# A change to a kernel

A Trainium2 kernel in raw Bass. Each change is traced through the code before it is run; then its result is given, and at the end why.

## The inputs

From the reference program:

~~~python
D_MODEL = 1024
BATCH = 1
SEQ = 512
DEPTH = 1
PLE_DIM = 256
D_MIX = D_MODEL
CONV_WIDTH = D_MIX // 2
CONV_HEADS = 8
POOL_WIDTH = D_MIX - CONV_WIDTH
POOL_WINDOWS = (2, 4, 8, 16)
POOL_GROUP = POOL_WIDTH // len(POOL_WINDOWS)
IN_PROJ_WIDTH = 3 * CONV_WIDTH + POOL_WIDTH
CONV_K = 3
PEER_HEADS = 8
PEER_QDIM = 256
PEER_HALF = PEER_QDIM // 2
N_KEYS = 128
N_EXPERTS = N_KEYS * N_KEYS
PEER_TOPK = 16
TOKEN_BLOCK = 128
EPS = 1e-6
DEPTH_2 = 2
CTX_LEN = 256
GRID_W = 64
N_MIXERS = 3
ROPE_BASE = 10000.0
BLOCK = 128
A_HEADS = 16
A_KV_HEADS = 4
A_GROUP = A_HEADS // A_KV_HEADS
A_HEAD_DIM = D_MODEL // A_HEADS
A_WIDTH = A_HEADS * A_HEAD_DIM
A_KV_WIDTH = A_KV_HEADS * A_HEAD_DIM
A_IN = 2 * A_WIDTH + 2 * A_KV_WIDTH
WINDOW = 128
B_HEADS = 16
B_NOPE = 64
B_ROPE = 32
B_V = 64
B_Q_LORA = D_MODEL // 2
B_KV_LORA = D_MODEL // 4
B_WIDTH = B_HEADS * B_V
B_IN = B_Q_LORA + B_KV_LORA + B_ROPE + B_WIDTH
C_INNER = 2 * D_MODEL
C_HEAD_DIM = 64
C_HEADS = C_INNER // C_HEAD_DIM
def setup_inputs(seed=0):
    out = dict(first_inputs(seed))
    for name, value in second_inputs(seed + 1).items():
        if name != "x":
            out[name + "_2"] = value
    return out
def setup_inputs(seed=0):
    import zlib
    import numpy as np
    out = dict(_drawn_inputs(seed))
    spreads = {}
    factors = {'g_ple': 7.696,
     'ctx_2': 3.675,
     'ada_b_2': 7.697,
     'norm_g_2': 8.0,
     'a_sink_2': 8.0,
     'b_q_norm_2': 8.0,
     'b_w_uq_2': 3.58,
     'b_kv_norm_2': 8.0}
    for name, (base, spread) in spreads.items():
        noise = np.random.default_rng([zlib.crc32(name.encode()), seed]).standard_normal(out[name].shape)
        drawn = base * np.exp(spread * noise) if base else spread * noise
        out[name] = __import__('jax').numpy.asarray(drawn.astype(out[name].dtype))
    for name, factor in factors.items():
        out[name] = (out[name] * factor).astype(out[name].dtype)
    return out
~~~

## The kernel

This version passes the check below. Parts that the changes do not touch are left out, as marked.

~~~python
import math
from collections import Counter
import numpy as np
import concourse.bass as bass
from concourse import mybir
from concourse.alu_op_type import AluOpType as ALU
F32 = mybir.dt.float32
F32R = mybir.dt.float32r
U32 = mybir.dt.uint32
AF = mybir.ActivationFunctionType
AX = mybir.AxisListType
P = 128
T = 512
NT = T // P
C = 256
TC = T + C
D = 1024
KC = D // P
# ... lines 19 to 29 left out
PICKED = P
# ... lines 31 to 37 left out
QUAD = 4
# ... lines 39 to 44 left out
UNITS = dict(w_in=16, w_o=8, w_q=16, up=KEYS, down=KEYS, ple=8, a_k=2, a_v=2, a_gate=8, a_q=8, a_out=8,
             b_kv=2, b_kr=1, b_q=4, b_gate=8, b_out=8)
# ... lines 47 to 50 left out
    at, out = 0, {}
# ... lines 52 to 55 left out
VEC, N_VEC = columns(VECTORS)
CON, N_CON = columns(CONSTANTS)
FIRST, N_UNITS = columns(UNITS)
def unit(name, n=0):
    return FIRST[name][0] + n
W_IN = [12, 13, 14, 15, 4, 8, 5, 9, 6, 10, 7, 11, 0, 1, 2, 3]
MIX_ORDER = [4, 5, 6, 7, 0, 1, 2, 3]
NORMS = {"mix": (KC, T, 0), "ffn": (KC, T, 4), "ple": (KC, T, 0), "a_ctx": (KC, C, 3), "a_x": (KC, T, 2),
# ... lines 64 to 70 stand in the diff
SQUARES += [(name, c) for c in range(6) for name in ("b_ctx", "b_x")]
SQUARES += [(name, c) for name in ("b_ctx", "b_x") for c in (6, 7)]
SQUARES += [("b_ckv_x", 0), ("b_ckv_x", 1), ("b_ckv_ctx", 0), ("b_ckv_ctx", 1)] + [("b_cq", c) for c in range(4)]
# ... lines 74 to 84 left out
    def tick(self, name, key, by=1):
        assert (name, key) not in self.value, (name, key)
        self.count[name] += by
        self.value[name, key] = self.count[name]
        return self.sem(name), by
    def at(self, name, key):
        value = self.known[name, key] if self.known else 1
        return self.sem(name), value
def write(nc, d, known):
    s = Signals(nc, known)
    tick, at = s.tick, s.at
    nc.alloc_sbuf_tensor("fence", [P, 92 * T], F32)
# ... lines 97 to 126 left out
    gathered = nc.alloc_sbuf_tensor("gathered", [P, T], F32)[:, :]
    fin_gain = nc.alloc_sbuf_tensor("fin_gain", [P, KC], F32)
    small = nc.alloc_sbuf_tensor("small", [P, 16, 8], F32)
    psum = nc.alloc_psum_tensor("psum", [P, 8 * T], F32)
    bank = [psum[:, b * T:(b + 1) * T] for b in range(8)]
    def V(name, col=0):
        first = VEC[name][0] + col
        return vec[:, first:first + 1]
    def K(name, rows=slice(0, P)):
        first, n = CON[name]
# ... lines 137 to 184 left out
    qr = [columns_at(8 * T + c * TC, TC) for c in range(5)] + [columns_at(72 * T + c * TC, TC) for c in range(2)] + [
        columns_at(88 * T, TC)]
    prob = [columns_at(first * T, 641) for first in (36, 38, 46, 90)]
    local_t = [[area(48, 4 * 3 * P), area(54, 4 * 3 * P)], [area(25, 4 * 3 * P), area(60, 4 * 3 * P)]]
    far_t = [[area(51, 2, TC), area(57, 2, TC)], [area(28, 2, TC), area(68, 2, TC)]]
    mask_r = rounded("mask_rounded", 24, T)
    SC = [psum[:, 0:2 * T], psum[:, 2 * T:4 * T]]
    PT = psum[:, 4 * T:6 * T]
    A_PT = [bank[4], bank[5]]
# ... lines 194 to 205 left out
    b_probt = [[area(first + 3 * half, TC // P, 2 * P) for half in range(2)] for first in (64, 10)]
    rope_rows = (slice(64, P), slice(0, 64))
    plain_rows = (slice(0, 64), slice(64, P))
# ... lines 209 to 215 stand in the diff
    def square_read(name, c):
        if name in GATHERED and c < KC - 1:
            return "gathered", (name, max(c, 1))
        return "norm_sum", (name, c)
    norm_src = {"mix": h, "ffn": h, "ple": h, "final": h, "a_x": h, "b_x": h, "out": h, "a_ctx": ctx, "b_ctx": ctx,
                "b_cq": cq, "b_ckv_x": ckv[:, :, 0:T], "b_ckv_ctx": ckv[:, :, T:TC]}
    norm_dst = norm_src | {"mix": xn, "ffn": xn, "ple": xn, "out": xn, "a_ctx": hc, "b_ctx": hc}
    def normed_at(name, c):
        return xn_a[:, c % 4, :] if name in ("a_x", "b_x") else norm_dst[name][:, c, :]
    def gain_of(name, c):
        of = {"mix": "g_mix", "ffn": "g_ffn", "ple": "g_ple", "final": "g_final", "out": "final_g", "b_cq": "q_norm",
# ... lines 227 to 229 left out
        if name == "a_x":
# ... lines 231 to 233 left out
    def shift_of(name, c):
        if name in ("mix", "ffn", "ple"):
            return None
        layer, j = "ab".index(name[0]), int(name.endswith("ctx"))
        return ada[:, layer, 0, c, j:j + 1]
    def norm_parts(name):
        return (ch, cl) if name.endswith("ctx") else (xh, xl)
    A_JOBS, B_JOBS = 16 * (TC // P), 16 * NT
    PROBS = 3
    def a_job(j):
        i, rest = divmod(j, 2 * (TC // P))
        return i, rest % 2, rest // 2
    def b_job(j):
# ... lines 247 to 253 stand in the diff
        return min(QUADS, n * QUADS // (KEYS - UNDER_ROUTER - LAST_UPS))
    ADA_AT = {}
    for name, n in [("w_in", n) for n in range(16)] + [("w_o", n) for n in range(8)] + [
            ("w_q", n // 3 * 2 + n % 3 // 2) for n in range(24)]:
        ADA_AT.setdefault(unit(name, n), []).append(len([j for js in ADA_AT.values() for j in js]))
# ... lines 259 to 293 left out
    def a_tiles(t):
        if t >= NT:
            return T, [4, 5]
        k0, k1 = max(0, t - 1), min(NT, t + 2)
        return T - (k1 - k0) * P, list(range(k0, k1)) + [4, 5]
    def tensor(PE):
# ... lines 300 to 309 left out
        def norm_sums(name):
            chunks = NORMS[name][0]
            for c in range(chunks):
                PE.wait_ge(*at("squared", (name, c)))
                sum_up(name, square(name, c), c == 0, c == chunks - 1).then_inc(*tick("norm_sum", (name, c)))
        def gathered_sums(name):
            chunks, width, _ = NORMS[name]
            PE.wait_ge(*at("gathered", (name, chunks - 2)))
            sum_up(name, sums[name][:, 0:width], True, False)
            PE.wait_ge(*at("squared", (name, chunks - 1)))
            sum_up(name, square(name, chunks - 1), False, True).then_inc(*tick("norm_sum", (name, chunks - 1)))
        def spread(name):
            part = NORMS[name][1] // 4
            if name == "mix":
                PE.wait_ge(*at("filled", "first"))
# ... lines 325 to 329 left out
        def chunk(u, b, k, parts, start, stop):
            w = u % 2
            if parts is not None:
                PE.wait_ge(*at("low", (parts, k)))
# ... lines 334 to 347 left out
        def dense(u, b, rh, rl, n, m, parts, ks, done, order=range(KC)):
            out, w = bank[b][0:m, 0:n], u % 2
            for k in order[:ks]:
                if parts is not None:
                    PE.wait_ge(*at("low", (parts, k)))
# ... lines 353 to 366 left out
        def on_context(u, b, m=P, parts=None):
            w = u % 2
            PE.wait_ge(*at("weights", u))
            for k in range(KC):
                if parts is not None:
                    PE.wait_ge(*at("low", (parts, k)))
# ... lines 373 to 416 left out
        for half in range(2):
# ... lines 418 to 421 left out
        def up_unit(i):
            if i >= 4:
                PE.wait_ge(*at("gelued", i - 4))
            elif i == 0:
                PE.wait_ge(*at("normed", ("ffn", KC - 1)))
# ... lines 427 to 494 left out
        norm_sums("ple")
# ... lines 496 to 500 left out
        spread("ple")
        on_x_pair(unit("ple"), (0, 1), "ple")
        for n in range(2, KC):
# ... lines 504 to 510 stand in the diff
        def rope(key, dst, b, rows, rot):
            PE.matmul(bank[b][0:rows, 0:T], rot, dst[0:rows, 0:T], start=True, stop=True).then_inc(
                *tick("rotated", key))
        on_context(unit("a_k"), 0, parts="a_ctx")
        PE.wait_ge(*at("gathered", ("a_x", KC - 2)))
        sum_up("a_x", sums["a_x"], True, False)
        PE.wait_ge(*at("gathered", ("final", KC - 2)))
        sum_up("a_x", sums["final"], False, False)
        sum_up("final", sums["final"], True, False)
        PE.wait_ge(*at("squared", ("a_x", KC - 1)))
        sum_up("a_x", square("a_x", KC - 1), False, False)
        PE.wait_ge(*at("squared", ("final", KC - 1)))
        sum_up("a_x", square("final", KC - 1), False, True).then_inc(*tick("norm_sum", ("a_x", KC - 1)))
        sum_up("final", square("final", KC - 1), False, True).then_inc(*tick("norm_sum", ("final", KC - 1)))
# ... lines 525 to 534 left out
        PE.wait_ge(*at("rooted", "final"))
        on_context(unit("a_v", 1), 3)
        PE.wait_ge(*at("roped", ("k", 0)))
# ... lines 538 to 550 left out
        for n in range(KC):
# ... lines 552 to 558 left out
            elif n == 2:
                PE.wait_ge(*at("vt", 1))
            elif n == 3:
                PE.wait_ge(*at("roped", ("k", 1)))
# ... lines 563 to 565 left out
        def q_rope(i):
            PE.wait_ge(*at("qr", i))
            rope(("q", i), qr[i], 2 * (i % 4), P, K("rot_a"))
        for i in range(8):
            if i < 4:
                PE.wait_ge(*at("a_silu", 4 + i))
                PE.wait_ge(*at("a_gate_ctx", 4 + i))
            else:
                PE.wait_ge(*at("roped", ("q", i - 4)))
# ... lines 575 to 581 stand in the diff
            lo, tiles = a_tiles(t)
            both = [(SC[half], slice(64 * half, 64 * half + 64)) for half in range(2)]
# ... lines 584 to 592 stand in the diff
            if t < NT:
                first = tiles[0]
                for sc, rows in both:
# ... lines 596 to 601 stand in the diff
                        cut = mask_r[:, 0:3 * P].rearrange("p (n c) -> p n c", c=P)[:, 0:3:2, :]
                    elif sides == [2]:
                        out, cut = sc[:, T - P:T], mask_r[:, 2 * P:3 * P]
                    else:
                        out, cut = sc[:, lo:lo + P], mask_r[:, 0:P]
# ... lines 607 to 620 stand in the diff
            PE.wait_ge(*at("normed", (key, j)))
            if j:
                PE.wait_ge(*at("prob_t", (key, j - 1)))
# ... lines 624 to 626 left out
        def a_weigh(i, piece):
            if piece == 0:
                for half in range(2):
                    PE.wait_ge(*at("prob_t", ("a", 12 * i + 6 + half)))
                if i:
                    PE.wait_ge(*at("a_gated", (i - 1, 1)))
            elif piece == 6:
                for half in range(2):
                    PE.wait_ge(*at("prob_t", ("a", 12 * i + 10 + half)))
                PE.wait_ge(*at("a_gated", (i, 0)))
            for half in range(2):
                kv = 2 * (i % 2) + half
                rows = slice(64 * half, 64 * half + 64)
                local, far = local_t[i % 2][half], far_t[i % 2][half]
                if piece < 2 or piece >= 6:
                    j = piece % 2
                    v = vt[:, 4 + j, kv * 64:(kv + 1) * 64]
                    if piece < 2:
                        last = PE.matmul(bank[6][rows, :], v, far[:, j, 0:T], start=j == 0, stop=False)
                    else:
                        last = PE.matmul(bank[6][rows, 0:C], v, far[:, j, T:TC], start=j == 0, stop=j == 1)
                else:
                    j = piece - 2
                    t0, t1 = max(0, j - 1), min(NT, j + 2)
                    cols = local[:, j * 3 * P + (t0 - j + 1) * P:j * 3 * P + (t1 - j + 1) * P]
                    last = PE.matmul(bank[6][rows, t0 * P:t1 * P], vt[:, j, kv * 64:(kv + 1) * 64], cols, start=False,
                                     stop=j == 3)
# ... lines 654 to 659 stand in the diff
                a_scores(j + 2)
            back, pieces = A_PIECES.get(t, (0, ()))
            if i >= back:
# ... lines 663 to 669 stand in the diff
            if n >= 3:
                PE.wait_ge(*at("a_out", n - 3))
            elif n < 2:
                PE.wait_ge(*at("exped", ("a", A_JOBS - 2 + n)))
            else:
                PE.wait_ge(*at("prob_t", ("a", A_JOBS - 1)))
# ... lines 676 to 680 left out
        for k in range(KC):
            if k == KC // 2:
                gathered_sums("b_ctx")
            chunk(unit("a_out", 6), 0, k, None, k == 0, k == KC - 1)
        spread("b_ctx")
# ... lines 686 to 707 left out
        for n in range(KC):
            if n < 4:
                PE.wait_ge(*at("cq", n))
            elif n == 4:
                PE.wait_ge(*at("roped", ("kr", 1)))
# ... lines 713 to 729 left out
        def project(pair, step):
            w = pair % 2
            if step == 0:
                PE.wait_ge(*at(f"pair{w}_loaded", pair))
                if pair:
                    PE.wait_ge(*at("qh", (pair - 1, 1)))
                    PE.wait_ge(*at("roped", ("qh", pair - 1, 1)))
# ... lines 737 to 747 left out
            else:
                i = step - 2
                if i:
                    PE.wait_ge(*at("qh", (pair, 0)))
                    PE.wait_ge(*at("roped", ("qh", pair, 0)))
# ... lines 753 to 757 left out
        def b_scores(j):
# ... lines 759 to 765 left out
            if t == 0:
                PE.wait_ge(*at("qh", (pair, half)))
                PE.wait_ge(*at("roped", ("qh", pair, half)))
# ... lines 769 to 771 left out
        def b_weigh(pair, two, piece):
            if piece == 0:
                PE.wait_ge(*at("prob_t", ("b", 8 * pair + 4 * two + 3)))
# ... lines 775 to 797 left out
        for piece in range(6):
            b_weigh(7, 1, piece)
        for n in range(KC):
# ... lines 801 to 803 left out
            elif n == 0:
                PE.wait_ge(*at("exped", ("b", B_JOBS - 1)))
                PE.wait_ge(*at("prob_t", ("b", B_JOBS - 1)))
# ... lines 807 to 811 left out
    def scalar(ACT):
        ACT.wait_ge(*at("filled", "eps"))
        def high_weights(u):
            if u >= N_UNITS:
                return
            ACT.wait_ge(*at(f"slot{u % RING}_loaded", u))
            if u >= 2:
                ACT.wait_ge(*at("unit", u - 2))
            ACT.activation(wh[u % 2], slots[u % RING], AF.Copy).then_inc(*tick("weights_high", u))
# ... lines 821 to 827 left out
        def root(name):
            chunks, width, b = NORMS[name]
            ACT.wait_ge(*at("norm_sum", (name, chunks - 1)))
# ... lines 831 to 836 left out
        def highs(name):
            for c in range(NORMS[name][0]):
                high = norm_parts(name)[0][:, c, :]
                ACT.wait_ge(*at("normed", (name, c)))
                if shift_of(name, c) is None:
                    ACT.activation(high, normed_at(name, c), AF.Copy).then_inc(*tick("high", (name, c)))
                else:
                    ACT.activation(high, normed_at(name, c), AF.Identity, bias=shift_of(name, c)).then_inc(
# ... lines 845 to 847 left out
        def high_part(name, k, src, high):
            ACT.activation(high, src, AF.Copy).then_inc(*tick("high", (name, k)))
# ... lines 850 to 858 left out
        for n in range(16):
# ... lines 860 to 865 left out
            if n % 2 == 0 and n < 12:
                ACT.wait_ge(*at("unit", u))
                ACT.activation(up[:, n, PAD:PAD + T] if n < 4 else z[:, (n - 4) // 2, :], bank[n % 4], AF.Copy).then_inc(
                    *tick(*taken(n)))
            if n % 2 == 0 and 6 <= n <= 12:
                c = (n - 6) // 2
                ACT.wait_ge(*at("z", c))
                ACT.activation(mix[:, c, :], z[:, c, :], AF.Copy, scale=V("conv_w", 4 + c)).then_inc(*tick("conv0", c))
        for g in range(4):
            ACT.wait_ge(*at("pool_sum", g))
            ACT.activation(mix[:, 4 + g, :], bank[4 + g], AF.Copy, scale=V("pool_scale", g)).then_inc(
# ... lines 877 to 893 left out
        for n in range(16):
# ... lines 895 to 897 left out
            if n % 2 == 0:
                ACT.wait_ge(*at("unit", u))
                ACT.activation(q[:, n, :], bank[n % 4], AF.Copy).then_inc(*tick("q_a", n))
# ... lines 901 to 925 left out
        for half in range(2):
            ACT.wait_ge(*at("x_turned", half))
            ACT.activation(x_rows[0:PICKED, half * T:(half + 1) * T], bank[6 + half][0:PICKED, :], AF.Copy).then_inc(
# ... lines 929 to 944 left out
        def stage_gates(i):
# ... lines 946 to 949 left out
            ACT.activation(stage[half % 2][:, :, where * QUAD:(where + 1) * QUAD],
                           bank[i % 4].rearrange("p (j k) -> p k j", j=QUAD), AF.Copy).then_inc(*tick("staged", i))
# ... lines 952 to 959 left out
        for a in range(3):
            ACT.wait_ge(*at("turned", a))
            ACT.activation(entry[a][:, PICKED:T], bank[a][:, PICKED:T], AF.Copy).then_inc(*tick("entered", a))
# ... lines 963 to 972 left out
        def hidden_high(e):
# ... lines 974 to 976 left out
            ACT.activation(hh[:, e % DOWN_RING, :], hidden[:, e % HID_RING, :], AF.Copy).then_inc(
# ... lines 978 to 988 left out
        for c in range(KC):
            ACT.wait_ge(*at("peer_added", c))
            square_chunk("ple", c)
        high_weights(unit("ple", 1))
        root("ple")
        highs("ple")
        def square_final(c):
            ACT.wait_ge(*at("ple_added", c))
            square_chunk("a_x", c)
# ... lines 998 to 1009 stand in the diff
                    square_chunk("a_ctx", c)
            elif n == 2:
                root("a_ctx")
                square_final(0)
                square_final(1)
            elif n == 3:
                highs("a_ctx")
# ... lines 1017 to 1020 left out
        high_weights(unit("a_k", 1))
        root("a_x")
        root("final")
        highs("a_x")
        for p in range(2):
# ... lines 1026 to 1029 left out
            ACT.activation(kt[:, p, 0:T], bank[(1, 5)[p]], AF.Copy).then_inc(*tick("kt", p))
        for p in range(2):
# ... lines 1032 to 1034 left out
            ACT.activation(v_rows[p][:, 0:T], bank[(2, 0)[p]], AF.Copy).then_inc(*tick("v_rows", p))
        def v_evict(p):
            ACT.wait_ge(*at("v_turned", p))
            ACT.activation(vt[:, :, p * P:(p + 1) * P], PT[:, 0:TC].rearrange("p (t v) -> p t v", v=P), AF.Copy).then_inc(
# ... lines 1039 to 1053 left out
        for i in range(8):
            u = unit("a_q", i)
            high_weights(u + 1)
# ... lines 1057 to 1059 left out
            ACT.activation(qr[i][:, 0:T], bank[2 * (i % 4)], AF.Copy, scale=A_SCALE).then_inc(*tick("qr", i))
        ACT.activation(mask_r[:, 3 * P:4 * P], K("ident"), AF.Copy)
        ACT.activation(mask_r[:, 0:3 * P], K("mask"), AF.Copy).then_inc(*tick("mask_r", 0))
# ... lines 1063 to 1068 left out
                           accum_out=sm[:, 2:3]).then_inc(*tick("exped", (key, j)))
        def a_exponents(j):
            exponents("a", j, prob, a_tiles(a_job(j)[2])[0], SINK + 1, j // 2 * 2 - 4)
        def a_turn(j):
# ... lines 1073 to 1079 stand in the diff
                    ACT.wait_ge(*at("weighed", ("a", i - 2, 1)))
            if near:
                first = tiles[0] * 2 * P + (t + 1) * P
                where = local[:, first:first + near * 2 * P].rearrange("p (n c) -> p n c", c=2 * P)[:, :, 0:P]
                ACT.activation(where, pt[:, 0:near * P].rearrange("p (n c) -> p n c", c=P), AF.Copy)
            there = far[:, :, t * P:(t + 1) * P]
            if near < 3:
                last = ACT.activation(there, pt[:, near * P:(near + 2) * P].rearrange("p (n c) -> p n c", c=P), AF.Copy)
            else:
                ACT.activation(there[:, 0, :], pt[:, 3 * P:4 * P], AF.Copy)
                last = ACT.activation(there[:, 1, :], bank[7][:, half * P:(half + 1) * P], AF.Copy)
            last.then_inc(*tick("prob_t", ("a", j)))
        a_exponents(0)
        a_exponents(1)
# ... lines 1094 to 1105 left out
        for n in range(6):
            high_weights(unit("a_out", n) + 1)
            if n:
                ACT.wait_ge(*at("a_out", n - 1))
                square_chunk("b_ctx", n - 1)
                square_chunk("b_x", n - 1)
        high_weights(unit("a_out", 7))
        ACT.wait_ge(*at("a_out", 5))
        square_chunk("b_ctx", 5)
        square_chunk("b_x", 5)
        for c in (6, 7):
# ... lines 1117 to 1129 stand in the diff
            u = unit("b_kv", n)
            if n:
                high_weights(u + 1)
            ACT.wait_ge(*at("unit", u))
            ACT.activation(ckv[:, n, 0:T], bank[(0, 4)[n]], AF.Copy).then_inc(*tick("ckv", n))
        u = unit("b_kr")
        high_weights(u + 1)
# ... lines 1137 to 1140 left out
        for i in range(2):
            ACT.activation(kh[0][:, i, 0:T], bank[2], AF.Copy).then_inc(*tick("kr_x", i))
        for n in range(4):
            u = unit("b_q", n)
            high_weights(u + 1)
            ACT.wait_ge(*at("unit", u))
            ACT.activation(cq[:, n, :], bank[B_BANKS[n]], AF.Copy).then_inc(*tick("cq", n))
# ... lines 1148 to 1170 left out
        for n in range(2 * (TC // P)):
            t, half = divmod(n, 2)
            ACT.wait_ge(*at("v_up", n))
            ACT.activation(vp[:, t, half * T:(half + 1) * T], bank[B_BANKS[n % 8]], AF.Copy).then_inc(*tick("vp", n))
        def project(pair, step):
            k, q = kh[pair % 2], qh[pair % 2]
            if step < 2:
# ... lines 1178 to 1182 left out
                ACT.activation(k[64:P, 1, cols], bank[7][64:P, 0:n], AF.Copy).then_inc(*tick("k_head", (pair, step)))
# ... lines 1184 to 1190 left out
        def b_turn(j):
# ... lines 1192 to 1195 left out
            ACT.activation(b_probt[t // 2][half][:, :, t % 2 * P:(t % 2 + 1) * P],
                           PT[:, 0:TC].rearrange("p (n c) -> p n c", c=P), AF.Copy).then_inc(*tick("prob_t", ("b", j)))
# ... lines 1198 to 1221 left out
    def vector(DVE):
        DVE.wait_ge(*at("vec_loaded", 0))
        def low_weights(u):
            if u >= N_UNITS:
                return
            DVE.wait_ge(*at("weights_high", u))
            DVE.tensor_tensor(wl[u % 2], slots[u % RING], wh[u % 2].bitcast(F32), ALU.subtract).then_inc(
                *tick("weights", u))
        def invert(name):
            width = NORMS[name][1]
            one = inverse[name][:, 0:width // 4 if name in SPREAD else width]
            DVE.wait_ge(*at("rooted", name))
            DVE.reciprocal(one, one).then_inc(*tick("rstd", name))
            if name in SPREAD:
                DVE.wait_ge(*at("spread", name))
            else:
                DVE.wait_ge(*at("rstd", name))
        def normalise_chunk(name, c):
            by = bank[SPREAD[name]] if name in SPREAD else inverse[name]
# ... lines 1241 to 1261 stand in the diff
        def step(key, inst):
            inst.then_inc(*tick("step", key))
            DVE.wait_ge(*at("step", key))
# ... lines 1265 to 1274 left out
        low_weights(unit("w_in"))
        low_weights(unit("w_in", 1))
        norm("mix")
        DVE.wait_ge(*at("cond", 0))
        for n in range(16):
# ... lines 1280 to 1291 left out
            elif n >= 8 and n % 2 == 0:
# ... lines 1293 to 1297 left out
                DVE.scalar_tensor_tensor(y[:, 0:T - 1], z[:, c, 1:T], V("conv_w", 8 + c), y[:, 0:T - 1],
                                         ALU.mult, ALU.add).then_inc(*tick("conv2", c))
# ... lines 1300 to 1308 left out
        for n in range(8):
# ... lines 1310 to 1313 left out
            DVE.tensor_tensor(h[:, n, :], bank[n % 4], h[:, n, :], ALU.add).then_inc(*tick("mixed_in", n))
# ... lines 1315 to 1326 left out
        def finish_gates(job):
# ... lines 1328 to 1332 left out
            DVE.tensor_tensor(gate[:, t, cols].rearrange("p (n k) -> p n k", k=TOPK), e,
                              tot.rearrange("p (t o) -> p t o", o=1).to_broadcast([P, NT, TOPK]), ALU.mult).then_inc(
                                  *tick("gated", job))
            DVE.wait_ge(*at("gated", job))
        def route(job):
# ... lines 1338 to 1387 left out
            DVE.tensor_tensor(ex[job % 2], top, top[:, :, 0:1].to_broadcast([P, NT, TOPK]), ALU.subtract).then_inc(
# ... lines 1389 to 1405 left out
        def use_row(j):
# ... lines 1407 to 1426 left out
            else:
                DVE.wait_ge(*at("row_used", ROWS.index(("v", entry - 1))))
                DVE.scalar_tensor_tensor(row_acc, one, weight_of, row_acc, ALU.mult, ALU.add).then_inc(
# ... lines 1430 to 1438 left out
        def one_hots(i):
            b = i % 4
            first = PICKED + i * QUAD
# ... lines 1442 to 1466 left out
        def hidden_low(e):
            DVE.wait_ge(*at("weighted", e))
            DVE.wait_ge(*at("hidden_high", e))
            DVE.tensor_tensor(hl[:, e % DOWN_RING, :], hidden[:, e % HID_RING, :],
                              hh[:, e % DOWN_RING, :].bitcast(F32), ALU.subtract).then_inc(*tick("hidden_low", e))
# ... lines 1472 to 1481 left out
        for n in range(KC):
            DVE.wait_ge(*at("summed_down", n))
            DVE.tensor_tensor(h[:, n, :], bank[n], h[:, n, :], ALU.add).then_inc(*tick("peer_added", n))
        DVE.wait_ge(*at("ada_used", (47, 1)))
        biased = ada_v.rearrange("p (a j) -> p a j", j=2)
        step("biased", DVE.tensor_tensor(biased, biased, ada_b.rearrange("p (a o) -> p a o", o=1).to_broadcast([P, 48, 2]),
                                         ALU.add))
        ng = vec[:, VEC["norm_g"][0]:VEC["norm_g"][0] + 16].rearrange("p (l c) -> p l c", c=KC)
        for j in range(2):
            for layer in range(2):
                gain = ada[:, layer, 1, :, j]
                DVE.scalar_tensor_tensor(gain, gain, 1.0, ng[:, layer, :], ALU.add, ALU.mult).then_inc(
                    *tick("gains", (j, layer)))
        DVE.wait_ge(*at("gains", (0, 0)))
        first = VEC["g_final"][0]
        step("fin_gain", DVE.tensor_tensor(fin_gain[:, :], ada[:, 0, 1, :, 0], vec[:, first:first + KC], ALU.mult))
        sinks = vec[:, VEC["sink"][0]:VEC["sink"][0] + 16]
        DVE.wait_ge(*at("peer_added", 7))
# ... lines 1500 to 1514 stand in the diff
        def rope(key, dst, b, rows, cos, sin, rotated=None):
            DVE.wait_ge(*at("rotated", rotated or key))
            DVE.tensor_tensor(tmp[rows, 0:T], bank[b][rows, 0:T], sin, ALU.mult).then_inc(*tick("rope_sin", key))
            step(("rope_cos", key), DVE.tensor_tensor(dst[rows, 0:T], dst[rows, 0:T], cos, ALU.mult))
            DVE.tensor_tensor(dst[rows, 0:T], dst[rows, 0:T], tmp[rows, 0:T], ALU.add).then_inc(*tick("roped", key))
            DVE.wait_ge(*at("roped", key))
        def context_sum(u, b, dst, rows=slice(0, P)):
            DVE.wait_ge(*at("unit_ctx", u))
            return DVE.tensor_reduce(dst, bank[b][rows, :].rearrange("p (a c) -> p c a", a=2), AX.X, ALU.add)
        def a_rope(key, dst, b):
            rope(key, dst, b, slice(0, P), K("cos_a"), K("sin_a"))
        for p in range(2):
            context_sum(unit("a_k", p), (0, 4)[p], kt[:, p, T:TC]).then_inc(*tick("kt_ctx", p))
        low_weights(unit("a_v", 0))
        a_rope(("k", 0), kt[:, 0, :], 6)
        low_weights(unit("a_v", 1))
        context_sum(unit("a_v", 0), 7, v_rows[0][:, T:TC]).then_inc(*tick("v_rows_ctx", 0))
        a_rope(("k", 1), kt[:, 1, :], 6)
        low_weights(unit("a_gate"))
        context_sum(unit("a_v", 1), 3, v_rows[1][:, T:TC]).then_inc(*tick("v_rows_ctx", 1))
        invert("final")
        for n in range(KC):
            u = unit("a_gate", n)
            low_weights(u + 1)
            normalise_chunk("final", n)
            context_sum(u, 2 * (n % 4) + 1, a_go[:, n, T:TC]).then_inc(*tick("a_gate_ctx", n))
        for i in range(8):
            u = unit("a_q", i)
            low_weights(u + 1)
            if i:
                a_rope(("q", i - 1), qr[i - 1], 2 * ((i - 1) % 4))
# ... lines 1546 to 1552 stand in the diff
            DVE.wait_ge(*at("scored", (key, j if scored is None else scored)))
            if sink is not None:
                step(("sunk", j), DVE.tensor_copy(sc[:, SINK:SINK + 1], sinks[:, sink:sink + 1]))
# ... lines 1556 to 1560 left out
            DVE.tensor_scalar(pr[:, 0:n], pr[:, 0:n], sm[:, 3:4], None, ALU.mult).then_inc(*tick("normed", (key, j)))
        def a_maxima(j):
            i, half, t = a_job(j)
            maxima("a", j, a_tiles(t)[0], SINK + 1, (i // 2) * 4 + 2 * (i % 2) + half if t == 0 else None,
                   j // 2 * 2)
        def a_normalise(j):
            normalise("a", j, prob, TC - a_tiles(a_job(j)[2])[0])
        def a_gates(i, part):
            chunk = (i % 2) * 4 + i // 2
            where, n = (slice(0, T), T) if part == 0 else (slice(T, TC), C)
            go = a_go[:, chunk, where]
            DVE.wait_ge(*at("weighed", ("a", i, part)))
# ... lines 1573 to 1584 stand in the diff
        a_gates(7, 0)
        a_gates(7, 1)
        DVE.wait_ge(*at("a_gated", (7, 1)))
        for k in range(KC):
            low_part("a_go_ctx", k, a_go[:, k, T:TC], ch[:, k, :], cl[:, k, :])
        for k in range(KC):
            low_part("a_go_x", k, a_go[:, k, 0:T], xh[:, k, :], xl[:, k, :])
        def context_out(n, b):
            gain = ada[:, 0, 2, n, 1:2]
            DVE.wait_ge(*at("unit_ctx", unit("a_out", n)))
            step(("a_ctx_out", n), DVE.scalar_tensor_tensor(ctx[:, n, :], bank[b][:, 0:C], gain, ctx[:, n, :],
                                                            ALU.mult, ALU.add))
            DVE.scalar_tensor_tensor(ctx[:, n, :], bank[b][:, C:2 * C], gain, ctx[:, n, :],
                                     ALU.mult, ALU.add).then_inc(*tick("a_ctx_out", n))
        def x_out(n, b):
            DVE.wait_ge(*at("unit", unit("a_out", n)))
            DVE.scalar_tensor_tensor(h[:, n, :], bank[b], ada[:, 0, 2, n, 0:1], h[:, n, :], ALU.mult, ALU.add).then_inc(
                *tick("a_out", n))
        for n in range(6):
            low_weights(unit("a_out", n) + 1)
            context_out(n, 2 * (n % 3) + 1)
            x_out(n, 2 * (n % 3))
        low_weights(unit("a_out", 7))
        context_out(6, 1)
# ... lines 1609 to 1616 stand in the diff
        norm("b_x")
        for n in range(2):
            context_sum(unit("b_kv", n), (1, 5)[n], ckv[:, n, T:TC]).then_inc(*tick("ckv_ctx", n))
        low_weights(unit("b_kr"))
        u = unit("b_kr")
        low_weights(u + 1)
        for i in range(2):
            context_sum(u, 3, kh[0][:, i, T:TC]).then_inc(*tick("kr_ctx", i))
        low_weights(unit("b_q", 1))
# ... lines 1626 to 1674 left out
        for n in range(KC):
# ... lines 1676 to 1678 left out
            DVE.scalar_tensor_tensor(h[:, n, :], bank[b], ada[:, 1, 2, n, 0:1], h[:, n, :], ALU.mult, ALU.add).then_inc(
# ... lines 1680 to 1682 left out
    def gpsimd(POOL):
# ... lines 1684 to 1690 left out
        last.then_inc(*tick("filled", "first"))
        POOL.wait_ge(*at("filled", "first"))
        def gather(name, c):
            total = sums[name][:, 0:NORMS[name][1]]
            if c == 0:
                return
            if c == 1:
                POOL.wait_ge(*at("squared", (name, 0)))
            else:
                POOL.wait_ge(*at("gathered", (name, c - 1)))
            POOL.wait_ge(*at("squared", (name, c)))
            POOL.tensor_tensor(total, square(name, 0) if c == 1 else total, square(name, c), ALU.add).then_inc(
                *tick("gathered", (name, c)))
# ... lines 1704 to 1707 left out
        for g, w in enumerate(POOL_WINDOWS):
            POOL.wait_ge(*at(*taken(g)))
            src, span, have = up[:, g, :], 1, T + 2 * PAD
            while span < w:
                dst = win[int(math.log2(span)) % 2]
                have -= span
                POOL.tensor_tensor(dst[:, 0:have], src[:, 0:have], src[:, span:span + have], ALU.add).then_inc(
# ... lines 1715 to 1721 left out
            POOL.tensor_tensor(pooled[:, g, :], pooled[:, g, :], up[:, g, PAD:PAD + T], ALU.subtract).then_inc(
# ... lines 1723 to 1733 left out
        for i in range(UNDER_ROUTER + 1):
            u = unit("up", i) + 1
            POOL.wait_ge(*at("weights_high", u))
            POOL.tensor_tensor(wl[u % 2], slots[u % RING], wh[u % 2].bitcast(F32), ALU.subtract).then_inc(
# ... lines 1738 to 1741 left out
                fetch_row(i - JOB_UNIT[2] - 1)
            for row in FETCH_AT.get(i, []):
                fetch_row(row + ROW_RING)
# ... lines 1745 to 1750 stand in the diff
        for c in range(6):
            gather("b_ctx", c)
            gather("b_x", c)
        gather("b_ctx", 6)
        gather("b_x", 6)
        for c in range(KC - 1):
            gather("out", c)
    def sync(SP):
        def load_unit(u):
            if RING <= u < N_UNITS:
                SP.wait_ge(*low_done(u - RING))
            if unit("down") <= u < unit("ple"):
# ... lines 1763 to 1865 left out
    for half in range(2):
# ... lines 1867 to 1873 left out
        at = CON[name][0]
# ... lines 1875 to 1888 left out
    both = np.concatenate([signed, cos, cos, signed]).astype(np.float32)
# ... lines 1890 to 1933 left out
    con, inv_count, both = constants()
# ... lines 1935 to 1956 left out
~~~

## The check

Each version is built for the chip and then run in the instruction-level simulator with its race detector on. The run must end, and the outputs must be finite and agree with the reference within bounds. A version can fail by a data race, a semaphore race, a deadlock, NaN or inf, wrong values, a read of memory that it has not written, or a refusal by the build. The simulator fills memory that was never written with NaN and refuses most reads of bytes that still belong to an earlier tile.

## Change 1, to the kernel above

~~~diff
--- before.py
+++ after.py
@@ -64,7 +64,7 @@
          "final": (KC, T, 3), "b_ctx": (KC, C, 7), "b_x": (KC, T, 6), "b_ckv_x": (2, T, 4), "b_ckv_ctx": (2, C, 3),
          "b_cq": (4, T, 2), "out": (KC, T, 1)}
 SPLIT_NORMS = ("mix", "ffn", "ple", "a_x", "a_ctx", "b_x", "b_ctx")
-GATHERED = ("ffn", "a_x", "final", "b_x", "b_ctx", "out")
+GATHERED = ("ffn", "a_ctx", "a_x", "final", "b_x", "b_ctx", "out")
 SPREAD = {"mix": 4, "ffn": 4, "ple": 2, "a_x": 2, "b_x": 6, "b_ctx": 7, "out": 1}
 SQUARES = [(name, c) for name in ("mix", "ffn", "ple", "a_ctx") for c in range(KC)]
 SQUARES += [(name, c) for c in range(KC) for name in ("a_x", "final")]
@@ -209,7 +209,7 @@
     xn_a = area(11, 4, T)
     rstd_2 = area(91, T)
     gathered_2 = area(10, T)
-    sums = {name: gathered_2 if name in ("final", "b_ctx") else gathered for name in GATHERED}
+    sums = {name: gathered_2 if name in ("a_ctx", "final", "b_ctx") else gathered for name in GATHERED}
     inverse = {name: rstd_2 if name in ("a_ctx", "final", "b_ctx", "b_ckv_ctx") else rstd for name in NORMS}
     def square(name, c):
         return squares[SQUARES.index((name, c)) % SQUARE_RING][:, 0:NORMS[name][1]]
@@ -247,7 +247,7 @@
         pair, rest = divmod(j, 2 * NT)
         return pair, rest % 2, rest // 2
     B_BANKS = [6, 7, 1, 5, 0, 4, 3, 2]
-    A_PIECES = {5: (0, (0, 1)), 0: (1, (2, 3)), 1: (1, (4, 5)), 2: (1, (6, 7))}
+    A_PIECES = {0: (1, (0, 1)), 1: (1, (2, 3)), 2: (1, (4, 5)), 4: (1, (6, 7))}
     B_PIECES = [0, 2, 2, 2]
     STEP_AT = {0: 0, 1: 1, 2: 2, 4: 3}
     def quads_before(n):
@@ -504,7 +504,7 @@
             PE.wait_ge(*at("sigmoid", n - 2))
             on_x(unit("ple", n), n % 2)
             if n == 2:
-                norm_sums("a_ctx")
+                gathered_sums("a_ctx")
             if n >= 4:
                 PE.wait_ge(*at("ple_gated", n - 4))
                 embed(n)
@@ -575,7 +575,6 @@
             on_both(unit("a_q", i), 2 * (i % 4), 2 * (i % 4) + 1)
             if i:
                 q_rope(i - 1)
-        q_rope(7)
         def a_scores(j):
             i, _, t = a_job(j)
             p = i % 2
@@ -584,9 +583,10 @@
             if j:
                 PE.wait_ge(*at("exped", ("a", j - 2)))
                 PE.wait_ge(*at("exped", ("a", j - 1)))
-            else:
-                PE.wait_ge(*at("mask_r", 0))
-                for n in range(8):
+            if t == 0:
+                PE.wait_ge(*at("roped", ("q", i)))
+            if j == 0:
+                for n in (4, 5):
                     PE.wait_ge(*at("roped", ("q", n)))
             for sc, rows in both:
                 last = PE.matmul(sc[:, T:TC], qr[i][rows, t * P:(t + 1) * P], kt[rows, p, T:TC], start=True, stop=True)
@@ -596,6 +596,8 @@
                     PE.matmul(sc[:, lo:T], qr[i][rows, t * P:(t + 1) * P], kt[rows, p, first * P:(tiles[-3] + 1) * P],
                               start=True, stop=False)
                 sides = [0] * (t > 0) + [2] * (t < NT - 1)
+                if j == 0:
+                    PE.wait_ge(*at("mask_r", 0))
                 for sc, rows in both:
                     if len(sides) == 2:
                         out = sc[:, lo:T].rearrange("p (n c) -> p n c", c=P)[:, 0:3:2, :]
@@ -607,14 +609,21 @@
                     last = PE.matmul(out, mask_r[:, 3 * P:4 * P], cut, start=False, stop=True)
             last.then_inc(*tick("scored", ("a", j)))
         def a_turn(j):
-            n = len(a_tiles(a_job(j)[2])[1])
-            if j:
+            t = a_job(j)[2]
+            n = len(a_tiles(t)[1])
+            if j and t <= NT:
                 PE.wait_ge(*at("prob_t", ("a", j - 2)))
                 PE.wait_ge(*at("prob_t", ("a", j - 1)))
+            elif j == 0:
+                PE.wait_ge(*at("roped", ("q", 6)))
+                PE.wait_ge(*at("roped", ("q", 7)))
             for half in range(2):
                 PE.wait_ge(*at("normed", ("a", j + half)))
                 for b in range(n):
-                    out = A_PT[half][:, b * P:(b + 1) * P] if b < 4 else bank[7][:, half * P:(half + 1) * P]
+                    if t > NT:
+                        out = bank[7][:, (2 * half + b) * P:(2 * half + b + 1) * P]
+                    else:
+                        out = A_PT[half][:, b * P:(b + 1) * P] if b < 4 else bank[7][:, half * P:(half + 1) * P]
                     last = PE.transpose(out, prob[(j + half) % 4][:, b * P:(b + 1) * P], K("ident"))
             last.then_inc(*tick("prob_turned", ("a", j)))
         def turn(key, j, probs, n):
@@ -654,6 +663,7 @@
             if piece in (5, 7):
                 last.then_inc(*tick("weighed", ("a", i, piece // 7)))
         a_scores(0)
+        q_rope(7)
         for j in range(0, A_JOBS, 2):
             i, _, t = a_job(j)
             if j + 2 < A_JOBS:
@@ -663,7 +673,7 @@
                 for piece in pieces:
                     a_weigh(i - back, piece)
             a_turn(j)
-        for piece in range(2, 8):
+        for piece in range(8):
             a_weigh(7, piece)
         PE.wait_ge(*at("a_gated", (7, 1)))
         for n in range(6):
@@ -998,12 +1008,12 @@
             square_chunk("final", c)
         for n in range(KC):
             u = unit("ple", n)
-            if n:
-                high_weights(u + 1)
             if n >= 2:
                 ACT.wait_ge(*at("ple_added", n - 2))
             ACT.wait_ge(*at("unit", u))
             ACT.activation(sig[n % 2], bank[n % 2], AF.Sigmoid).then_inc(*tick("sigmoid", n))
+            if n < KC - 1:
+                high_weights(u + 2)
             if n == 1:
                 ACT.wait_ge(*at("ctx_loaded", 0))
                 for c in range(KC):
@@ -1073,7 +1083,8 @@
             i, half, t = a_job(j)
             lo, tiles = a_tiles(t)
             near = len(tiles) - 2
-            local, far, pt = local_t[i % 2][half], far_t[i % 2][half], A_PT[half]
+            local, far = local_t[i % 2][half], far_t[i % 2][half]
+            pt = A_PT[half] if t <= NT else bank[7][:, 2 * half * P:2 * (half + 1) * P]
             if half == 0:
                 ACT.wait_ge(*at("prob_turned", ("a", j)))
                 if t == 0 and i >= 2:
@@ -1117,13 +1128,13 @@
             ACT.wait_ge(*at("a_ctx_out", c))
             square_chunk("b_ctx", c)
         root("b_ctx")
+        high_weights(unit("b_kv"))
         highs("b_ctx")
+        high_weights(unit("b_kv", 1))
         ACT.wait_ge(*at("a_out", 6))
         square_chunk("b_x", 6)
-        high_weights(unit("b_kv"))
         ACT.wait_ge(*at("a_out", 7))
         square_chunk("b_x", 7)
-        high_weights(unit("b_kv", 1))
         root("b_x")
         highs("b_x")
         for n in range(2):
@@ -1241,21 +1252,21 @@
             DVE.scalar_tensor_tensor(normed_at(name, c), norm_src[name][:, c, :], gain_of(name, c),
                                      by[:, 0:NORMS[name][1]], ALU.mult, ALU.mult).then_inc(
                                          *tick("normed", (name, c)))
+        def norm_low(name, c):
+            high, low = (x[:, c, :] for x in norm_parts(name))
+            shift = shift_of(name, c)
+            DVE.wait_ge(*at("high", (name, c)))
+            DVE.scalar_tensor_tensor(low, normed_at(name, c), 0.0 if shift is None else shift, high.bitcast(F32),
+                                     ALU.add, ALU.subtract).then_inc(*tick("low", (name, c)))
         def norm(name):
-            def low_part(c):
-                high, low = (x[:, c, :] for x in norm_parts(name))
-                shift = shift_of(name, c)
-                DVE.wait_ge(*at("high", (name, c)))
-                DVE.scalar_tensor_tensor(low, normed_at(name, c), 0.0 if shift is None else shift, high.bitcast(F32),
-                                         ALU.add, ALU.subtract).then_inc(*tick("low", (name, c)))
             invert(name)
             chunks = NORMS[name][0]
             for c in range(chunks):
                 normalise_chunk(name, c)
                 if name in SPLIT_NORMS and c:
-                    low_part(c - 1)
+                    norm_low(name, c - 1)
             if name in SPLIT_NORMS:
-                low_part(chunks - 1)
+                norm_low(name, chunks - 1)
         def low_part(name, k, src, high, low):
             DVE.wait_ge(*at("high", (name, k)))
             DVE.tensor_tensor(low, src, high.bitcast(F32), ALU.subtract).then_inc(*tick("low", (name, k)))
@@ -1500,15 +1511,20 @@
         low_weights(unit("ple", 1))
         norm("ple")
         for n in range(KC):
-            if n:
-                low_weights(unit("ple", n) + 1)
             DVE.wait_ge(*at("sigmoid", n))
             DVE.wait_ge(*at("embedded", n))
             DVE.tensor_tensor(sig[n % 2], sig[n % 2], bank[4 + n % 4], ALU.mult).then_inc(*tick("ple_gated", n))
             DVE.wait_ge(*at("ple_gated", n))
             DVE.tensor_tensor(h[:, n, :], h[:, n, :], sig[n % 2], ALU.add).then_inc(*tick("ple_added", n))
+            if n < KC - 1:
+                low_weights(unit("ple", n) + 2)
             if n == 2:
-                norm("a_ctx")
+                invert("a_ctx")
+                for c in range(KC):
+                    normalise_chunk("a_ctx", c)
+            elif n == 3:
+                for c in range(KC):
+                    norm_low("a_ctx", c)
         DVE.wait_ge(*at("ple_added", 7))
         low_weights(unit("a_k", 1))
         norm("a_x")
@@ -1546,7 +1562,6 @@
             context_sum(u, 2 * (i % 4) + 1, qr[i][:, T:TC]).then_inc(*tick("qr_ctx_sum", i))
             DVE.wait_ge(*at("qr_ctx_sum", i))
             DVE.tensor_scalar(qr[i][:, T:TC], qr[i][:, T:TC], A_SCALE, None, ALU.mult).then_inc(*tick("qr_ctx", i))
-        a_rope(("q", 7), qr[7], 6)
         DVE.wait_ge(*at("a_silu_ctx", 7))
         def maxima(key, j, lo, hi, sink=None, scored=None):
             sc, sm = SC[j % 2], small[:, j % 16, :]
@@ -1573,12 +1588,13 @@
             DVE.tensor_tensor(go, bank[6][:, 0:n], go, ALU.mult).then_inc(*tick("a_gated", (i, part)))
         a_maxima(0)
         a_maxima(1)
+        a_rope(("q", 7), qr[7], 6)
         for j in range(0, A_JOBS, 2):
             i, _, t = a_job(j)
             a_normalise(j)
             a_normalise(j + 1)
-            if i and t in (2, 3):
-                a_gates(i - 1, t - 2)
+            if i and t in (3, 5):
+                a_gates(i - 1, t // 5)
             if j + 2 < A_JOBS:
                 a_maxima(j + 2)
                 a_maxima(j + 3)
@@ -1609,8 +1625,8 @@
         context_out(7, 3)
         DVE.wait_ge(*at("a_ctx_out", 7))
         norm("b_ctx")
+        low_weights(unit("b_kv"))
         x_out(6, 0)
-        low_weights(unit("b_kv"))
         x_out(7, 2)
         low_weights(unit("b_kv", 1))
         DVE.wait_ge(*at("a_out", 7))
@@ -1745,6 +1761,8 @@
         for kind, n in ROW_STEPS[JOBS:]:
             for j in ROWS_AT[kind, n]:
                 fetch_row(j + ROW_RING)
+        for c in range(KC - 1):
+            gather("a_ctx", c)
         for c in range(KC - 1):
             gather("a_x", c)
             gather("final", c)
~~~

### Trace

1. Hunks, in order.
- `GATHERED` gains "a_ctx"; `sums["a_ctx"]` is `gathered_2`, shared with "final" and "b_ctx".
- `A_PIECES` moves pieces to t=0,1,2,4, all back 1.
- PE: `gathered_sums("a_ctx")` at ple n=2 (bank 3).
- PE: `q_rope(7)` (bank 6) moves behind `a_scores(0)`; waits on `roped`, `mask_r` move.
- PE `a_turn`: t=5 writes bank 7, skips `prob_t`; j=0 waits `roped` q6, q7. Tail runs pieces 0..7.
- ACT: `high_weights(u + 2)` after sigmoid n (`wh`); `pt` for t=5 in bank 7; b_kv weights move earlier.
- DVE: `norm_low` lifted out; `low_weights(+2)` after `ple_added` (`wl`); a_ctx norm split over n=2,3; `a_rope` q7 after the first maxima; `a_gates` at t=3,5; `low_weights(b_kv)` before `x_out(6, 0)`.
- Pool: `gather("a_ctx", 0..6)`.

2. a_ctx squares. `square_read` now gives `gathered (a_ctx, max(c,1))` for c<7 and `norm_sum (a_ctx, 7)` for c=7. Pool ticks the first for c=1..6, `gathered_sums` the second. `SQUARE_RING` and `square_chunk` are left out. A ring wait of ACT at n=1 on an earlier a_ctx square could need only Pool, and Pool's gather needs only ACT's earlier squares. PE consumes at n=2, after `sigmoid 0`. No cycle appears. Shape: `sums[name][:, 0:256]`, fp32 SBUF, legal on Pool.

3. `gathered_2` reuse. Can `gather("final", 1)` overwrite it before PE reads the a_ctx total? It waits `squared (final, 1)`. ACT issues `square_final` at n=2 after `root("a_ctx")`, which waits `norm_sum (a_ctx, 7)`. That tick sits on the matmul after the read, and the Trainium skill, TensorE: Matmul & The Clock Gate, states that matmuls end in program order. Closed. Is an earlier tenant of `area(10, T)` still live? The write follows `squared (a_ctx, 0)`, after sigmoid 1. The "ple" norm writes `xn`, whose placement is left out. `xn_a` starts at area 11. By sigmoid 1 DVE's `low (ple, 7)` is done, since the unit consumed all chunks; `xn` is dead then.

4. ple weights, ACT. Old calls: ple 2..7 and a_k 0 at n=1..7. New calls: u+2 at n=0..6, the same units. `high_weights(u+2)` waits `unit u`, already awaited for the sigmoid. PE at n=2 waits `sigmoid 0`, then weights of ple 2, which need `weights_high` (after sigmoid 0) and DVE's `low_weights` after `ple_added 0`. That needs `embedded 0`. The loop embeds only n>=4 and the first embeds sit in lines 496 to 500, left out; the old DVE also needed `embedded 0` before the weights of ple 2. For n=3: DVE passes trip 3 (`embedded 3`) before weights of ple 5; old code did this before ple 5 at trip 4's head, the same position. PE n=4: `on_x(ple 4)` needs DVE's low at the end of trip 2, placed before `invert("a_ctx")`. `embed(4)` needs `ple_gated 0`. Weights of ple 6 need trip 4, which needs `embedded 4`, issued at PE n=4. No cycle.

5. Split norm. DVE trip 2: `invert` needs `rooted`, ACT n=2. `normalise_chunk` c=0..7 writes `hc[:, c, :]`, eight distinct chunks, so deferring the lows overwrites nothing. ACT n=3: sigmoid 3, `high_weights(ple 5)`, `highs("a_ctx")`, which needs only `normed`. DVE trip 3: `low_weights(ple 5)`, then `norm_low` on `high`. All are met. `inverse["a_ctx"]` is `rstd_2`, rewritten by `root("final")` on ACT after `highs("a_ctx")` waited every `normed`. Ordered.

6. First scores. SC covers banks 0..3. q ropes use banks 0 (q4), 2 (q5), 4 (q6), 6 (q7); context sums use 1, 3, 5, 7. `a_scores(0)` waits `roped` q0, q4, q5. DVE's `qr_ctx_sum 5` (bank 3) is issued and waited in trip 5, before `a_rope(q5)` in trip 6. Banks 0..3 are free. Does the t=4 read of `qr[i][:, T:TC]` follow `qr_ctx i`? For i<7 `a_rope(i)` comes later on DVE after self-waits. For i=7 `qr_ctx 7` is followed by the maxima and `a_rope(q7)`, with `step` waits in between. The mask matmul keeps its `mask_r` wait.

7. Cycle at the start? PE: `a_scores(0)`, `q_rope(7)` (waits `qr 7`), `a_scores(2)` (waits `exped` 0, 1), `a_turn(0)`. DVE: maxima 0, 1, `a_rope(q7)`, normalise 0, 1. The rope needs `rotated`, issued before `a_scores(2)`. `mask_r` follows `qr 7` on ACT. `a_turn(0)` writes banks 4, 5 after `roped` q6, q7, which cover the bank 4, 5 and 7 readers. Bank 6 is first weighed at j=12, long after. `rope` uses `tmp` while ACT writes `prob` 0, 1 at areas 36, 38; the placement of `tmp` is left out. No cycle.

8. Bank 7 at t=5. With j=12i+10, PE writes bank 7 columns 0:256 and 256:512, n=2. The last ACT reads of bank 7 are at t=1 and t=2 (`near` = 3). `a_turn` at t=3 waited `prob_t` of t=2, so those reads are done. Meanwhile ACT reads banks 4, 5 for t=4: other banks. ACT reads bank 7 for both halves after `prob_turned`, which ticks on the last transpose. `near` = 0, so `pt[:, 0:256]` viewed [128, 2, 128] matches `there`. The next turn, t=0, writes banks 4, 5 and waits `prob_t` j-2, j-1 of t=5. Those copies come later on ACT than the t=4 copies; the Trainium skill, PSUM — Partial Sum Buffer, gives ScalarE a strict FIFO queue, and the counted `prob_t` value includes the t=4 ticks. The next bank 7 write at t=1 follows the same wait.

9. Weighing, i=1 (head 0). t=0: piece 0 waits `prob_t` 6, 7. t=2: piece 5 ticks `weighed (0,0)`. DVE at t=3 runs normalise, then `a_gates(0, 0)`: met. PE t=4 (j=20): `a_scores(22)`, piece 6 waits `prob_t` 10, 11 and `a_gated (0,0)`. DVE t=5: `5 // 5` = 1, waits `weighed (0,1)` from PE t=4, which needs `exped` 20, 21; their maxima came in DVE's t=3 trip. Piece 0 of head 1 at j=24 waits `a_gated (0,1)`, issued before maxima 24, 25, needing nothing later. ACT overwrites `local_t[0]` at i=2, t=0 only after `weighed (0,1)`. Tail: head 6 ends at i=7 t=4; `a_weigh(7, 0)` waits `a_gated (6,1)`; DVE's `a_gates(7, 0)`, `(7, 1)` alternate with pieces 5, 6, 7. Every head gets all eight pieces. Does `prob[j % 4]` reuse hold? ACT's `exponents` receives `j // 2 * 2 - 4`, unchanged; its body is left out.

10. b_kv weights. `high_weights(b_kv)` waits `unit (a_out 6)`. PE runs it in chunks, with `gathered_sums("b_ctx")` at k=4, then `spread("b_ctx")`. ACT's `root("b_ctx")` needs only that sum; the unit tick is in left-out lines. `high_weights(b_kv 1)` waits `unit (a_out 7)`, after `highs("b_ctx")`. DVE: `norm("b_ctx")` needs those highs, which now follow `unit (a_out 6)`, whose weights were already made. `low_weights(b_kv)` needs `weights_high`, ticked before the highs. `x_out(6)` follows, ACT's `a_out 6` wait follows `unit (a_out 7)`. Does a_out 7 on PE need DVE's `a_out 6`? It uses bank 2, unit 6 bank 0; the printed lines show no such wait, and DVE reaches `x_out(6)` without ACT's second call anyway.

11. Forecast. No printed line yields a certain fault. The riskiest new access is the t=5 transpose into bank 7 without its own `prob_t` wait; it is closed by `PE.wait_ge(*at("prob_t", ("a", j - 1)))` at t=3 and at the following t=0. The remaining risk is a race or cycle through left-out placements. The version is expected to pass.

Verdict before the run: it passes the check (chance of passing: 72 in 100).

### Result

The version passed the check. It also gave the right result on a Trainium2 chip.

## Why change 1 passed

A near version failed with a data race:

~~~text
PsumBankConflict: PSUM bank conflict (core 0): PE WRITE(psum) and the earlier Activation READ(psum) both use PSUM bank 4, partitions 0-31, and nothing orders them: the earlier instruction is Activation instruction #1164 and engine PE is only synchronized with Activation instructions through #1163.
Prior Instruction I-17439 : ACT Activation wait:S[prob_turned]>=5 out=[dt.float32@arena_49_set+26624:[[47104, 128], [768, 2], [1, 128]]] in=[dt.float32@psum_set+2048:[[4096, 128], [1, 256]], 0, 1, 0] func=ActivationFunctionType.Copy  update:S[prob_t]++1
[cut]
~~~

From that version to this one:

~~~diff
--- before.py
+++ after.py
@@ -611,12 +611,9 @@
         def a_turn(j):
             t = a_job(j)[2]
-            n, first = len(a_tiles(t)[1]), 2 * (t == NT + 1)
-            if j and t == NT + 1:
-                PE.wait_ge(*at("prob_t", ("a", j - 4)))
-                PE.wait_ge(*at("prob_t", ("a", j - 3)))
-            elif j:
+            n = len(a_tiles(t)[1])
+            if j and t <= NT:
                 PE.wait_ge(*at("prob_t", ("a", j - 2)))
                 PE.wait_ge(*at("prob_t", ("a", j - 1)))
-            else:
+            elif j == 0:
                 PE.wait_ge(*at("roped", ("q", 6)))
                 PE.wait_ge(*at("roped", ("q", 7)))
@@ -624,5 +621,8 @@
                 PE.wait_ge(*at("normed", ("a", j + half)))
                 for b in range(n):
-                    out = A_PT[half][:, (first + b) * P:(first + b + 1) * P] if b < 4 else bank[7][:, half * P:(half + 1) * P]
+                    if t > NT:
+                        out = bank[7][:, (2 * half + b) * P:(2 * half + b + 1) * P]
+                    else:
+                        out = A_PT[half][:, b * P:(b + 1) * P] if b < 4 else bank[7][:, half * P:(half + 1) * P]
                     last = PE.transpose(out, prob[(j + half) % 4][:, b * P:(b + 1) * P], K("ident"))
             last.then_inc(*tick("prob_turned", ("a", j)))
@@ -1083,6 +1083,7 @@
             i, half, t = a_job(j)
             lo, tiles = a_tiles(t)
-            near, at_col = len(tiles) - 2, 2 * P * (t == NT + 1)
-            local, far, pt = local_t[i % 2][half], far_t[i % 2][half], A_PT[half]
+            near = len(tiles) - 2
+            local, far = local_t[i % 2][half], far_t[i % 2][half]
+            pt = A_PT[half] if t <= NT else bank[7][:, 2 * half * P:2 * (half + 1) * P]
             if half == 0:
                 ACT.wait_ge(*at("prob_turned", ("a", j)))
@@ -1095,6 +1096,5 @@
             there = far[:, :, t * P:(t + 1) * P]
             if near < 3:
-                first = near * P + at_col
-                last = ACT.activation(there, pt[:, first:first + 2 * P].rearrange("p (n c) -> p n c", c=P), AF.Copy)
+                last = ACT.activation(there, pt[:, near * P:(near + 2) * P].rearrange("p (n c) -> p n c", c=P), AF.Copy)
             else:
                 ACT.activation(there[:, 0, :], pt[:, 3 * P:4 * P], AF.Copy)
~~~

The weakest place is the t=5 transpose in PE's `a_turn`, where `if j and t <= NT` skips the `prob_t` waits. The deciding rule comes from the Trainium skill, PSUM — Partial Sum Buffer: two engines collide on one bank and quadrant even at disjoint columns. The message agrees.

The line `out = bank[7][:, (2 * half + b) * P:(2 * half + b + 1) * P]` keeps the change right. Within the attention loop ACT otherwise reads bank 7 only when `near` is 3 (t=1, 2), and PE's t=3 turn already waited for those `prob_t` ticks. The following t=0 turn waits for j-2 and j-1, the t=5 copies, before banks 4, 5 and later 7 are rewritten.

The near version wrote t=5 into `A_PT[half]`, columns 256:512, and waited only for j-4 and j-3, the t=3 copies. I-17439 is ACT's t=4 copy of half 0: `prob_turned>=5` is the fifth turn (j=8), `psum_set+2048` is 4 × 512, bank 4, 256 columns wide, and 26624 is 51 × 512 + 4 × 128, the t=4 columns of `far_t[0][0]`. The PE instruction is cut from the message; it is likely the first j=10 transpose, in the same bank with no wait on that copy. The near version on a chip: not run.

The trace in hindsight. Step 8 decided it: t=5 writes bank 7 while ACT reads banks 4 and 5, the t=3 wait clears bank 7's earlier readers, and the t=0 wait protects the return. The near version broke at that spot. 

Steps 2 (`SQUARE_RING`, `square_chunk`), 3 (`xn`), 4 (the first embeds), 7 (`tmp`), 9 (`exponents`) and 10 (the a_out 6 and 7 code on PE) rested on left-out lines. The pass settles the doubt of step 11 for the simulator: no race or cycle was reported through those places. The chip run gave the right result.

To carry over. When a PE wait on a PSUM reader is dropped or moved back so that transposes overlap an eviction, check by bank, not by column, which copies can still be in flight. Other columns of the same bank and quadrant collide when nothing orders the two engines; another bank needs an order too: here an earlier wait covers its last reader and a later wait covers its reuse.
